# A change to a kernel

A Trainium2 kernel in raw Bass. Each change is traced through the code before it is run; then its result is given, and at the end why.

## The inputs

From the reference program:

~~~python
D_MODEL = 1024
BATCH = 1
SEQ = 256
DEPTH = 2
POOL_WINDOWS = (2, 4, 8, 16)
POOL_GROUP = 128
POOL_WIDTH = POOL_GROUP * len(POOL_WINDOWS)
ATTN_HEADS = 8
HEAD_DIM = 64
ATTN_WIDTH = ATTN_HEADS * HEAD_DIM
MOBA_BLOCK = 256
MOBA_TOPK = 3
Q_CHUNK = 64
RNN_BLOCKS = 10
RNN_BLOCK = 128
RNN_WIDTH = RNN_BLOCKS * RNN_BLOCK
RNN_CONV = 4
RG_C = 8.0
D_FF = 2816
FFN_CONV = 3
EPS = 1e-6
NEG_INF = -1e30
N_EVEN = (DEPTH + 1) // 2
N_ODD = DEPTH // 2
N_MIXERS = 2
N_SSD_LAYERS = (DEPTH + N_MIXERS - 1) // N_MIXERS
N_MLA_LAYERS = DEPTH // N_MIXERS
N_SUBLAYERS = 3
FFN_RES_WEIGHT = 0.5
NORM_EPS = 1e-6
SSD_EXPAND = 2
D_INNER = SSD_EXPAND * D_MODEL
SSD_HEAD_DIM = 64
SSD_HEADS = D_INNER // SSD_HEAD_DIM
SSD_GROUPS = 8
SSD_HEADS_PER_GROUP = SSD_HEADS // SSD_GROUPS
SSD_STATE = 128
SSD_CONV = 5
SSD_CHUNK = 128
SSD_CONV_CH = D_INNER + 2 * SSD_GROUPS * SSD_STATE
SSD_IN = D_INNER + SSD_CONV_CH + 2 * SSD_HEADS
SSD_NORM_GROUP = D_INNER // SSD_GROUPS
MLA_HEADS = 16
def setup_inputs(seed=0):
    out = dict(first_inputs(seed))
    for name, value in second_inputs(seed + 1).items():
        if name != "x":
            out[name + "_2"] = value
    return out
def setup_inputs(seed=0):
    import zlib
    import numpy as np
    out = dict(_drawn_inputs(seed))
    spreads = {}
    factors = {'pa_q_gain': 4.872,
     'pa_k_gain': 5.288,
     'rg_conv_b': 2.82,
     'rg_b_a': 8.0,
     'rg_b_x': 8.0,
     'ffn_conv_b': 4.939,
     'ssd_conv_b_2': 7.462,
     'ssd_d_2': 8.0,
     'ssd_norm_g_2': 3.054,
     'mla_q_norm_g_2': 8.0,
     'mla_kv_norm_g_2': 7.453,
     'mla_q_head_g_2': 8.0,
     'mla_k_head_g_2': 8.0}
    for name, (base, spread) in spreads.items():
        noise = np.random.default_rng([zlib.crc32(name.encode()), seed]).standard_normal(out[name].shape)
        drawn = base * np.exp(spread * noise) if base else spread * noise
        out[name] = jnp.asarray(drawn.astype(out[name].dtype))
    for name, factor in factors.items():
        out[name] = (out[name] * factor).astype(out[name].dtype)
    return out
~~~

## The kernel

This version passes the check below. Parts that the changes do not touch are left out, as marked.

~~~python
from contextlib import ExitStack
import numpy as np
import concourse.bass as bass
from concourse import mybir
F32 = mybir.dt.float32
F32R = mybir.dt.float32r
I32 = mybir.dt.int32
BF16 = mybir.dt.bfloat16
ALU = mybir.AluOpType
ACT = mybir.ActivationFunctionType
AX = mybir.AxisListType
P = 128
T = 256
D = 1024
KD = D // P
# ... lines 16 to 18 left out
RAW = 4
SPLIT = 2
HALF = SLAB // 2
RNN = 10
HEADS1, HD1 = 8, 64
SSD_H, SSD_G = 32, 8
MLA_H = 16
EPS = 1e-6
# ... lines 27 to 34 left out
N0, _n = {}, 0
for _name, _s in STAGES:
    N0[_name] = _n
# ... lines 38 to 59 left out
COL, _c = {}, 0
# ... lines 61 to 67 left out
    COL[_name] = _c
    _c += _s
NPAR = _c
CON, _c = {}, 0
# ... lines 72 to 74 left out
    CON[_name] = _c
    _c += _s
NCON = _c
# ... lines 78 to 93 left out
    def link(self, ins):
        self.wait(self.put(ins))
# ... lines 96 to 102 left out
def build(nc, x, slabs, par, con, tab, small, cvec, pos, wmod, out):
    with ExitStack() as ctx:
# ... lines 105 to 114 left out
        XH = sb("XH", [P, KD, T], F32R)
        XL = sb("XL", [P, KD, T], F32R)
        hh_at = (nc.sbuf_base + 31) // 32 * 32
        HH = sb("HH", [P, KF, T], F32R)
        hl_at = (nc.sbuf_base + 31) // 32 * 32
        HL = sb("HL", [P, KF, T], F32R)
        A1 = sb("A1", [P, 16, T])
        A2 = sb("A2", [P, 16, T])
        S = sb("S", [P, 4096])
        PAR = sb("PAR", [P, NPAR])
        CN = sb("CN", [P, NCON])
# ... lines 126 to 129 left out
        MOD = sb("MOD", [P, 2 * 72])
        MG = sb("MG", [P, 2 * 24])
        GT = sb("GT", [P, 2 * 24])
        R = sb("R", [P, 2 * T])
        c4 = sb("c4", [P, 4 * RNN])
        tiny = sb("tiny", [P, 256])
        zero = sb("zero", [1, P], BF16)
        CS = sb("CS", [P, T])
# ... lines 138 to 149 left out
        QH = over("QH", [P, MLA_H, T], F32, hh_at)
        KH = over("KH", [P, MLA_H, T], F32, hl_at)
        SW = A2[:, 0:12, :].rearrange("p a (b c) -> p (a b) c", c=P)
        INV = A2[:, 12:16, :]
        DIST = A1[:, 8:10, :].rearrange("p a t -> p (a t)")
        VT1 = A1[:, 10:14, :].rearrange("p (k a) t -> p k (a t)", k=2)
        VT2 = A2[:, 0:8, :].rearrange("p (k a) t -> p k (a t)", k=2)
        KPS, KR = A2[:, 8, :], A2[:, 9, :]
        PAD = 16
        UP = over("UP", [P, 3, 4, PAD + T], F32, hh_at)
        VRAW = over("VRAW", [P, 4, T], F32, hl_at)
        CAT1 = over("CAT1", [P, KD, T], F32, hl_at + 4 * T * 4)
        bank = [ctx.enter_context(nc.psum_tensor(f"bank{b}", [P, 512], F32)) for b in range(8)]
        names = """par_loaded late_loaded hi_ready lo_ready slab_used even_evacuated odd_evacuated
            x_ready h_ready pair_summed resid_ready squares_ready squares_folded sum_ready norm_ready
            diag_ready spread_ready scaled_ready xh_ready lin_ready gelu_ready first_queries vec_steps act_steps pool_steps
            identr_ready cond_ready cond_loaded mod_summed mod_taken mod_ready zero_ready
            angle_ready table_ready decay_z decay_u decay_l c4_ready
            qk_squares qk_sum qk_var qk_norm v_kept v_turned vt_ready pooled pool_mixed pool_kept
            cat_hi scores_ready shift_ready exp_ready prob_ready turn_ready turned_ready
            head_ready head_kept
            ri_ready it_ready ix_ready rg_exp rg_arg rg_root
# ... lines 172 to 179 stand in the diff
        mod_loaded = [sem(f"mod_loaded{k}") for k in range(2)]
        evacuated = (q["even_evacuated"], q["odd_evacuated"])
        block = ctx.enter_context(nc.Block())
        def col(name, k=0, i=None, step=0):
            at = COL[name] + k
            return PAR[:, at:at + 1] if i is None else PAR[:, bass.ds(i * step + at, 1)]
        def col_span(name, w, k=0):
            return PAR[:, COL[name] + k:COL[name] + k + w]
        def con_mat(name, w=P):
            return CN[:, CON[name]:CON[name] + w]
        ident, ones = con_mat("ident"), con_mat("ones")
        def up_count(name, s):
            return evacuated[s % 2], (EV0, OD0)[s % 2][name] + s // 2 + 1
        @block.sync
        def _(sp):
            sp.dma_start(X[:], x).then_inc(q["par_loaded"], 16)
            sp.dma_start(CN[:], con).then_inc(q["par_loaded"], 16)
            sp.dma_start(PAR[:], par).then_inc(q["par_loaded"], 16)
            def load(k, n, i=None):
                sp.wait_ge(q["lo_ready"], plus(2 * (n - RAW + 1), i, 2 * RAW))
                src = slabs[n] if i is None else slabs[i * RAW + n]
                sp.dma_start(raw[:, k, :], src).then_inc(raw_loaded[k], 16)
# ... lines 202 to 214 left out
        def _(pe):
            mm = nc.tensor.matmul
# ... lines 217 to 269 left out
            def down_stage(stage, before=None):
                pe.wait_ge(q["h_ready"], HID[stage] + 1)
                for b in range(4, 8):
                    mm(bank[b][:, 0:2], zero[:, :], zero[:, 0:2], start=True, stop=False,
                       skip_group_check=True)
# ... lines 275 to 309 left out
            def attention(done, heads, query, key, value, pairs):
                def scores(h):
                    if h >= 2:
                        pe.wait_ge(q["exp_ready"], done + h - 1)
                    for j in range(2):
                        last = mm(bank[h % 2][:, j * T:(j + 1) * T], query(h, j), key(h),
                                  start=(j == 0), stop=(j == 1), skip_group_check=True)
                    last.then_inc(q["scores_ready"], 1)
                def turn(h):
                    pe.wait_ge(q["prob_ready"], done + h + 1)
                    if h >= 2:
                        pe.wait_ge(q["turned_ready"], done + h - 1)
                    for k in range(2):
                        for j in range(2):
                            at = (h % 2) * 512 + j * T + k * P
                            last = nc.tensor.transpose(bank[2 + h % 2][:, k * T + j * P:k * T + (j + 1) * P],
                                                       S[:, at:at + P], ident)
                    last.then_inc(q["turn_ready"], 1)
                def output(h):
                    pe.wait_ge(q["turned_ready"], done + h + 1)
                    pair, row = h // 2, h % 2 * 64
                    if row == 0 and pair >= 2:
                        pe.wait_ge(q["head_kept"], pairs + pair - 1)
                    for k in range(2):
                        at = 1024 + (h % 2) * 512 + k * T
                        last = mm(bank[4 + pair % 2][row:row + 64, 0:T], value(h, k),
                                  S[:, at:at + T], start=(k == 0), stop=(k == 1), skip_group_check=True)
                    last.then_inc(q["head_ready"], 1)
                scores(0)
                scores(1)
                for h in range(heads):
                    if h + 2 < heads:
                        scores(h + 2)
                    turn(h)
                    if h:
                        output(h - 1)
                output(heads - 1)
# ... lines 347 to 368 left out
            for g in range(4):
                last = mm(bank[6 + g // 2][:, g % 2 * T:(g % 2 + 1) * T], SW[:, g, :],
                          UP[:, 0, g, PAD:PAD + T], start=(g % 2 == 0), stop=(g % 2 == 1),
                          skip_group_check=True)
# ... lines 373 to 378 left out
            def gates(s):
# ... lines 380 to 383 left out
                mm(bank[4 + s % 2][:, 0:T], SW[:, 4 + s, :], S[:, at:at + T], start=True, stop=False,
                   skip_group_check=True)
# ... lines 386 to 404 left out
            def ssd_between(s):
# ... lines 406 to 410 left out
                if s == 22:
                    pe.wait_ge(q["exponents_ready"], 1)
                    pe.wait_ge(q["xs_turned"], 8)
                    for v in range(4):
                        src = S[0:64, 2048 + (v // 2) * T + v % 2 * P:2048 + (v // 2) * T + v % 2 * P + P]
# ... lines 416 to 453 left out
            for h in range(SSD_H):
# ... lines 455 to 464 left out
                for j in range(2):
                    last = mm(bank[6 + pair % 2][row:row + 64, 0:T], XST[:, j, pair, row:row + 64],
                              MT[:, h % 2, j, :], start=(j == 0), stop=(j == 1), skip_group_check=True)
                last.then_inc(q["y_ready"], 1)
            group_sums(SSD_G - 1, 6).then_inc(q["ysum_ready"], 1)
            def spread(g):
# ... lines 471 to 473 left out
                mm(bank[g % 4][:, 0:T], ones, A2[:, g, :], start=True, stop=True).then_inc(q["yspread_ready"], 1)
# ... lines 475 to 478 left out
            up_stage("g01_up", 8)
            down_stage("g01_down")
            norm()
            up_stage("g10_up", 9)
            down_stage("g10_down")
# ... lines 484 to 507 stand in the diff
                    if m % 2 == 0:
                        pe.wait_ge(q["lo_ready"], 2 * n + m // 2 + 1)
                        if s >= 2:
                            pe.wait_ge(q["mq_kept"], 2 * s + m // 2 - 3)
                    for kt in range(3):
                        last = three(bank[s % 2 * 2 + m // 2][:, m % 2 * T:(m % 2 + 1) * T], n, 4 * m + kt,
                                     XH[:, kt, :], XL[:, kt, :], start=(m % 2 == 0 and kt == 0))
                    if m == 1:
                        last.then_inc(q["first_queries"], 1)
                last.then_inc(q["slab_used"], 1)
                if s:
                    mq_sum(2 * s - 2)
                    mq_sum(2 * s - 1)
            mq_sum(6)
# ... lines 522 to 533 stand in the diff
                    if m % 4 == 0:
                        pe.wait_ge(q["lo_ready"], 2 * n + m // 4 + 1)
                    if m % 2 == 0:
# ... lines 537 to 559 stand in the diff
                      lambda h, j: QH[:, h, j * P:(j + 1) * P],
                      lambda h: KH[:, h, :],
                      lambda h, k: VT2[:, k, h * 64:(h + 1) * 64], HEADS1 // 2)
            up_stage("mla_out", 12)
            norm(6)
            up_stage("g11_up", 13)
            down_stage("g11_down")
        @block.scalar
        def _(act):
            f = nc.scalar.activation
            def split_hi(n, i=None):
# ... lines 571 to 575 left out
                for h in range(2):
                    at = slice(h * HALF, (h + 1) * HALF)
                    f(hi[:, n % SPLIT, at], raw[:, n % RAW, at], ACT.Copy).then_inc(q["hi_ready"], 1)
# ... lines 579 to 589 left out
            def norm(stage, layer=0, shift=None, bank_of_sums=3, then=None):
# ... lines 591 to 593 left out
                for m, w in ((0, 2), (2, 2), (4, 2), (6, 1), (7, 1)):
                    if k:
                        act.wait_ge(q["resid_ready"], 8 * (k - 1) + m + w)
                    f(S[:, m * T:(m + w) * T], X[:, m:m + w, :].rearrange("p a t -> p (a t)"),
                      ACT.Square).then_inc(q["squares_ready"], w)
                act.wait_ge(q["sum_ready"], k + 1)
                f(tiny[:, 52:54], bank[bank_of_sums][:, 0:2], ACT.Sqrt, scale=1.0 / D,
                  bias=tiny[:, 59:60]).then_inc(q["norm_ready"], 1)
                split_hi(N0[stage] + 1)
                for kt in range(KD):
                    act.wait_ge(q["scaled_ready"], 8 * k + kt + 1)
                    if shift is None:
                        f(XH[:, kt, :], S[:, kt * T:(kt + 1) * T], ACT.Copy).then_inc(q["xh_ready"], 1)
                    else:
                        f(XH[:, kt, :], S[:, kt * T:(kt + 1) * T], ACT.Identity,
                          bias=MOD[:, 72 * layer + shift + kt:72 * layer + shift + kt + 1]).then_inc(q["xh_ready"], 1)
                if then is not None:
                    f(tiny[:, 61:62], tiny[:, 60:61], then)
            def conv_ffn(stage, layer):
                def pair(p, i=None):
                    b = p % 2
                    for side in range(2):
# ... lines 616 to 620 left out
                        for m in range(2):
                            k = 2 * p + m + 22 * side
                            last = f(S[:, b * 1024 + side * 512 + m * T:b * 1024 + side * 512 + (m + 1) * T],
                                     bank[n % 4][:, m * T:(m + 1) * T], ACT.Identity,
                                     scale=col(f"fconv{layer}", 88 + k, i, 4),
                                     bias=col(f"fconvb{layer}", k, i, 4))
# ... lines 627 to 637 left out
            def gated_ffn(stage):
                def pair(p, i=None):
                    b = p % 2
                    n = N0[stage] + 2 * p
# ... lines 642 to 645 left out
                    f(S[:, 2048 + b * 512:2560 + b * 512], bank[n % 4][:, :],
                      ACT.Silu).then_inc(evacuated[0], 1)
# ... lines 648 to 653 left out
                pair(10)
            def attention(done, heads, scale, scores, cat, pairs):
                def exps(h):
                    act.wait_ge(q["shift_ready"], done + h + 1)
                    if h >= 2:
# ... lines 659 to 665 stand in the diff
                def keep_pair(p):
                    act.wait_ge(q["head_ready"], done + 2 * p + 2)
                    f(cat(p), bank[4 + p % 2][:, 0:T], ACT.Copy).then_inc(q["head_kept"], 1)
                exps(0)
                for h in range(heads):
                    if h + 1 < heads:
                        exps(h + 1)
                    act.wait_ge(q["turn_ready"], done + h + 1)
                    if h >= 2:
                        act.wait_ge(q["head_ready"], done + h - 1)
                    at = 1024 + h % 2 * 512
                    f(S[:, at:at + 512], bank[2 + h % 2][:, :], ACT.Copy).then_inc(q["turned_ready"], 1)
                    if h % 2 and h >= 3:
                        keep_pair((h - 3) // 2)
                keep_pair(heads // 2 - 1)
            cats = [0]
            def cat_hi(cat):
                cats[0] += 1
                for k in range(4):
                    last = f(XH[:, 2 * k:2 * k + 2, :], cat[:, 2 * k:2 * k + 2, :], ACT.Copy)
# ... lines 686 to 692 left out
            for s in range(8):
                split_hi(s + 2)
                act.wait_ge(q["slab_used"], s + 1)
                if s < 2:
                    if s == 0:
                        act.wait_ge(q["pool_steps"], 1)
                    f(UP[:, 0, 2 * s:2 * s + 2, PAD:PAD + T],
                      bank[s % 4][:, :].rearrange("p (a t) -> p a t", a=2), ACT.Copy).then_inc(evacuated[s % 2], 1)
                elif s < 6:
                    f(S[:, (s - 2) * 512:(s - 1) * 512], bank[s % 4][:, :],
                      ACT.Square).then_inc(q["qk_squares"], 1)
                else:
                    f(VRAW[:, 2 * (s - 6):2 * (s - 5), :],
                      bank[s % 4][:, :].rearrange("p (a t) -> p a t", a=2), ACT.Copy).then_inc(evacuated[s % 2], 1)
                if 3 <= s <= 6:
                    at = 2048 + (s - 3) * 512
                    act.wait_ge(q["qk_var"], s - 2)
                    f(S[:, at:at + 512], S[:, at:at + 512], ACT.Sqrt).then_inc(q["qk_norm"], 1)
            act.wait_ge(q["v_turned"], 1)
# ... lines 712 to 718 stand in the diff
            for g in range(4):
                last = f(CAT1[:, g, :], bank[6 + g // 2][:, g % 2 * T:(g % 2 + 1) * T], ACT.Copy,
                         scale=col("pool_scale", g))
            last.then_inc(q["act_steps"], 1)
            act.wait_ge(q["act_steps"], 1)
            act.wait_ge(q["head_kept"], 4)
            cat_hi(CAT1)
            for s in range(3):
                split_hi(N0["pa_out"] + s + 2)
            norm("f0_up", bank_of_sums=6, then=ACT.Gelu_apprx_tanh)
            conv_ffn("f0_up", 0)
            def softplus_1():
                f(tiny[:, 20:30], col_span("lam", 10), ACT.Abs).then_inc(q["act_steps"], 1)
                act.wait_ge(q["act_steps"], 2)
                f(tiny[:, 20:30], tiny[:, 20:30], ACT.Exp, scale=-1.0).then_inc(q["decay_z"], 1)
                f(tiny[:, 50:51], col("a_log"), ACT.Exp).then_inc(q["decay_z"], 1)
            def softplus_2():
                act.wait_ge(q["decay_u"], 1)
                f(tiny[:, 40:50], tiny[:, 30:40], ACT.Ln).then_inc(q["decay_l"], 1)
            down_stage("f0_down", {3: softplus_1, 4: softplus_2})
            norm("rg_in", then=ACT.Gelu_apprx_tanh)
            def gate_tanhs(s):
                act.wait_ge(q["ri_ready"], s + 1)
                f(A1[:, s, :], bank[4 + s % 2][:, 0:T], ACT.Tanh, scale=0.5,
                  bias=c4[:, 2 * RNN + s:2 * RNN + s + 1])
                f(S[:, 512 + s % 2 * T:512 + (s % 2 + 1) * T], bank[4 + s % 2][:, T:2 * T], ACT.Tanh,
                  scale=0.5, bias=c4[:, 3 * RNN + s:3 * RNN + s + 1]).then_inc(q["it_ready"], 1)
            act.wait_ge(q["c4_ready"], 1)
            for s in range(RNN):
# ... lines 748 to 753 left out
                f(S[:, s % 2 * T:(s % 2 + 1) * T], bank[n % 4][:, T:2 * T], ACT.Identity,
                  scale=col("rconv", 30 + s), bias=col("rconvb", s)).then_inc(q["lin_ready"], 1)
# ... lines 756 to 759 left out
            for s in range(RNN):
                at = 1024 + s * T
                f(S[:, at:at + T], A1[:, s, :], ACT.Tanh, scale=c4[:, s:s + 1],
                  bias=c4[:, s:s + 1]).then_inc(q["act_steps"], 1)
                act.wait_ge(q["act_steps"], 2 + RNN + s + 1)
                f(A1[:, s, :], A1[:, s, :], ACT.Exp, scale=c4[:, RNN + s:RNN + s + 1],
                  bias=c4[:, RNN + s:RNN + s + 1]).then_inc(q["rg_exp"], 1)
# ... lines 767 to 788 left out
            for s in range(25):
# ... lines 790 to 792 left out
                if s < 16:
                    if s >= 2:
                        act.wait_ge(q["silu_ready"], s - 1)
                    for m in range(2):
                        last = f(S[:, s % 2 * 512 + m * T:s % 2 * 512 + (m + 1) * T],
                                 bank[n % 4][:, m * T:(m + 1) * T], ACT.Identity,
                                 scale=col("sconv", 64 + 2 * s + m), bias=col("sconvb", 2 * s + m))
# ... lines 800 to 802 left out
                elif s == 16:
                    ssd_silu(15)
                    f(S[0:64, 2048:2304], bank[n % 4][0:64, 0:T], ACT.Identity,
                      bias=PAR[0:64, COL["dt_bias"]:COL["dt_bias"] + 1]).then_inc(evacuated[0], 1)
                else:
                    f(A1[:, 2 * (s - 17):2 * (s - 16), :],
                      bank[n % 4][:, :].rearrange("p (a t) -> p a t", a=2), ACT.Silu).then_inc(evacuated[s % 2], 1)
                if s == 17:
                    act.wait_ge(evacuated[0], EV0["ssd_in"] + 9)
                    f(S[0:64, 2304:2560], S[0:64, 2048:2304], ACT.Abs).then_inc(q["act_steps"], 1)
                    act.wait_ge(q["act_steps"], 2 + 2 * RNN + 1)
                    f(S[0:64, 2304:2560], S[0:64, 2304:2560], ACT.Exp, scale=-1.0).then_inc(q["dt_z"], 1)
# ... lines 815 to 818 left out
            def group_squares(g):
                act.wait_ge(q["yz_ready"], 2 * g + 2)
                f(S[:, g % 2 * 512:(g % 2 + 1) * 512].rearrange("p (a t) -> p a t", a=2),
                  A1[:, 2 * g:2 * g + 2, :], ACT.Square).then_inc(q["ysq_ready"], 1)
            for h in range(SSD_H):
# ... lines 824 to 830 left out
                f(E[:, 2:6:3, :], bank[b + 1][:, T:2 * T].rearrange("p (a t) -> p a t", a=2), ACT.Exp,
                  bias=cols[:, 3, 32 + h:33 + h]).then_inc(q["decay_made"], 1)
                act.wait_ge(q["decay_made"], h + 1)
                f(E[:, 1, :], E[:, 1, :], ACT.Copy, scale=cols[:, 0, h:h + 1])
                f(E[:, 2, :], E[:, 2, :], ACT.Copy, scale=cols[:, 1, 32 + h:33 + h]).then_inc(q["decay_ready"], 1)
# ... lines 836 to 838 left out
            f(tiny[:, 61:62], tiny[:, 60:61], ACT.Sqrt)
            act.wait_ge(q["ysum_kept"], 1)
            f(tiny[:, 80:96], tiny[:, 64:80], ACT.Sqrt, scale=1.0 / 256, bias=tiny[:, 59:60]).then_inc(q["yroot_ready"], 1)
            for g in range(SSD_G):
                act.wait_ge(q["yn_ready"], g + 1)
                f(HH[:, 2 * g:2 * g + 2, :], A1[:, 2 * g:2 * g + 2, :], ACT.Copy).then_inc(q["yh_ready"], 1)
# ... lines 845 to 850 left out
            gated_ffn("g10_up")
            down_stage("g10_down")
            norm("mla_in", 1, 24)
            for s in range(3):
                n = N0["mla_in"] + s
# ... lines 856 to 873 stand in the diff
                    split_hi(n + 2)
                    act.wait_ge(q["first_queries"], u // 2 + 1)
# ... lines 876 to 911 stand in the diff
            cat_hi(A1)
            for s in range(3):
                split_hi(N0["mla_out"] + s + 2)
            norm("g11_up", 1, 48, 6, ACT.Silu)
            gated_ffn("g11_up")
            down_stage("g11_down")
        @block.vector
        def _(dve):
            v = nc.vector
            step = Steps(dve, q["vec_steps"])
            stt = v.scalar_tensor_tensor
            def two(ap, a=2):
                return ap.rearrange("p (a t) -> p a t", a=a)
            def split_lo(n, i=None, halves=(0, 1)):
                if n >= NSLABS:
                    return
                for h in halves:
                    dve.wait_ge(q["hi_ready"], plus(2 * n + h + 1, i, 8))
                    at = slice(h * HALF, (h + 1) * HALF)
                    v.tensor_tensor(lo[:, n % SPLIT, at], raw[:, n % RAW, at],
                                    hi[:, n % SPLIT, at].bitcast(F32), ALU.subtract).then_inc(q["lo_ready"], 1)
# ... lines 933 to 1025 left out
            def hidden(buf, stage, p, i=None, made=None):
                at = 2 * p
                hh, hl = ((HH[:, at:at + 2, :], HL[:, at:at + 2, :]) if i is None else
# ... lines 1029 to 1032 left out
            def conv_ffn(stage, layer, gelus):
                def pair(p, i=None):
                    b = p % 2
                    for side in range(2):
# ... lines 1037 to 1052 left out
                        last.then_inc(evacuated[side], 1)
# ... lines 1054 to 1067 left out
            def gated_ffn(stage):
                def gated_pair(p, i=None):
                    b = p % 2
                    n = N0[stage] + 2 * p
                    split_lo(n + 2, i)
                    split_lo(n + 3, i)
# ... lines 1074 to 1081 left out
                    hh, hl = ((HH[:, at:at + 2, :], HL[:, at:at + 2, :]) if i is None else
                              (HH[:, bass.ds(i * 4 + at, 2), :], HL[:, bass.ds(i * 4 + at, 2), :]))
                    v.tensor_copy(hh, two(buf)).then_inc(evacuated[1], 1)
                    e, val = up_count(stage, 2 * p + 1)
                    dve.wait_ge(e, plus(val, i, 2))
                    v.tensor_tensor(hl, two(buf), hh.bitcast(F32), ALU.subtract).then_inc(q["h_ready"], 1)
                gated_pair(0)
                gated_pair(1)
                with dve.Fori(0, 4) as i:
                    step.enter(i, 2)
                    gated_pair(2, i)
# ... lines 1093 to 1099 stand in the diff
                        s = two(bank[h % 2][:, :])
                    else:
                        if h >= 2:
                            dve.wait_ge(q["turn_ready"], done + h - 1)
                        buf = S[:, h % 2 * 512:h % 2 * 512 + 512]
                        step.link(stt(out=buf, in0=DIST, scalar=slopes[h] / scale, in1=bank[h % 2][:, :],
                                      op0=ALU.mult, op1=ALU.add))
# ... lines 1107 to 1113 stand in the diff
                        maxima(h + 1)
                    t = tiny[:, h % 2 * 8:h % 2 * 8 + 8]
                    dve.wait_ge(q["exp_ready"], done + h + 1)
                    step.link(v.reciprocal(t[:, 6:8], t[:, 4:6]))
                    for j in range(2):
                        at = h % 2 * 512 + j * T
                        last = v.tensor_scalar(S[:, at:at + T], S[:, at:at + T], t[:, 6 + j:7 + j], None,
                                               ALU.mult)
                    last.then_inc(q["prob_ready"], 1)
            cats = [0]
            def cat_lo(cat):
                for k in range(4):
                    dve.wait_ge(q["cat_hi"], 4 * cats[0] + k + 1)
                    v.tensor_tensor(XL[:, 2 * k:2 * k + 2, :], cat[:, 2 * k:2 * k + 2, :],
                                    XH[:, 2 * k:2 * k + 2, :].bitcast(F32), ALU.subtract).then_inc(q["x_ready"], 2)
                cats[0] += 1
            def log1p_rest(z, u, lg, tmp, y, out_):
                step.link(v.tensor_scalar(tmp, u, 1.0, None, ALU.is_equal))
                step.link(stt(out=u, in0=u, scalar=-1.0, in1=tmp, op0=ALU.add, op1=ALU.add))
                step.link(v.reciprocal(u, u))
# ... lines 1134 to 1136 left out
                return stt(out=out_, in0=y, scalar=0.0, in1=lg, op0=ALU.max, op1=ALU.add)
# ... lines 1138 to 1143 left out
            v.tensor_copy(maskr[:, :], CN[:, CON["mask_f"]:CON["mask_f"] + 2 * P]).then_inc(q["identr_ready"], 1)
# ... lines 1145 to 1147 left out
            def head_norm(s):
                at = 2048 + (s - 2) * 512
                dve.wait_ge(q["qk_norm"], s - 1)
                stt(out=A1[:, 2 * (s - 2):2 * (s - 1), :], in0=two(bank[s][:, :] if s < 4 else bank[s - 4][:, :]),
                    scalar=col("q_gain" if s < 4 else "k_gain"), in1=two(S[:, at:at + 512]),
                    op0=ALU.mult, op1=ALU.mult).then_inc(evacuated[s % 2], 1)
# ... lines 1154 to 1245 left out
            for s in range(25):
                n = N0["ssd_in"] + s
                split_lo(n + 2)
                if s < 16:
                    dve.wait_ge(q["lin_ready"], LIN["ssd_in"] + s + 1)
                    marks = [0, 0]
                    for k, d in ((0, 2), (1, 1), (3, -1), (4, -2)):
                        for m in range(2):
                            base = s % 2 * 512 + m * T
                            src = bank[n % 4][:, m * T:(m + 1) * T]
                            if d > 0:
                                zt, src = S[:, base + d:base + T], src[:, 0:T - d]
                            else:
                                zt, src = S[:, base:base + T + d], src[:, -d:T]
# ... lines 1260 to 1301 left out
            for h in range(SSD_H):
# ... lines 1303 to 1317 left out
                v.tensor_tensor(MT[:, h % 2], E[:, 0:4, :].rearrange("p (j a) t -> p j (a t)", j=2),
                                two(bank[g % 2][:, :]), ALU.mult).then_inc(q["mt_ready"], 1)
# ... lines 1320 to 1323 left out
            v.tensor_copy(tiny[:, 78:80], bank[6][:, T:T + 2]).then_inc(q["ysum_kept"], 1)
# ... lines 1325 to 1331 left out
            def group_rest(g):
                dve.wait_ge(q["yh_ready"], g + 1)
                v.tensor_tensor(HL[:, 2 * g:2 * g + 2, :], A1[:, 2 * g:2 * g + 2, :],
                                HH[:, 2 * g:2 * g + 2, :].bitcast(F32), ALU.subtract).then_inc(q["h_ready"], 1)
            diagonal(0)
            diagonal(1)
            for g in range(SSD_G):
# ... lines 1339 to 1341 left out
                for k in (2 * g, 2 * g + 1):
                    last = stt(out=A1[:, k, :], in0=A1[:, k, :], scalar=col("snorm", k), in1=bank[g % 4][:, 0:T],
# ... lines 1344 to 1354 left out
            residual("g01_down", 16)
            norm("g10_up", 24, 72)
            gated_ffn("g10_up")
            down_stage("g10_down")
            residual("g10_down", 24)
# ... lines 1360 to 1416 stand in the diff
            gated_ffn("g11_up")
            down_stage("g11_down")
            residual("g11_down", 40, more=False)
        @block.gpsimd
        def _(pool):
# ... lines 1422 to 1426 left out
            pool.dma_start(A2[:, 0:12, :].rearrange("p a t -> p (a t)"), small).then_inc(q["late_loaded"], 16)
            pool.dma_start(A2[:, 12:16, :].rearrange("p a t -> p (a t)"), tab[:, 0:4 * T]).then_inc(q["late_loaded"], 16)
# ... lines 1429 to 1431 left out
            for e in evacuated:
                pool.wait_ge(e, 1)
            src = UP[:, 0]
            for lvl in range(4):
                w = 1 << lvl
                dst = UP[:, 1 + lvl % 2]
                prev = src if lvl == 0 else UP[:, 1 + (lvl - 1) % 2]
# ... lines 1439 to 1450 left out
            def unit(k, n, i, layer, load):
# ... lines 1452 to 1454 left out
                half = D // 2
# ... lines 1456 to 1462 left out
                if load:
                    pool.wait_ge(q["mod_summed"], plus(n + 1, i, 2))
                    src = wmod[n + 2] if i is None else wmod[i * 2 + (n + 2)]
# ... lines 1466 to 1490 left out
def _constants():
# ... lines 1492 to 1511 left out
    rows = np.arange(T).reshape(2, P).T
# ... lines 1513 to 1517 left out
def _layout(i):
# ... lines 1519 to 1550 left out
    def rows(a):
# ... lines 1552 to 1589 left out
~~~

## The check

Each version is built for the chip and then run in the instruction-level simulator with its race detector on. The run must end, and the outputs must be finite and agree with the reference within bounds. A version can fail by a data race, a semaphore race, a deadlock, NaN or inf, wrong values, a read of memory that it has not written, or a refusal by the build. The simulator fills memory that was never written with NaN and refuses most reads of bytes that still belong to an earlier tile.

## Change 1, to the kernel above

~~~diff
--- before.py
+++ after.py
@@ -172,8 +172,8 @@
             silu_ready dt_kept dt_z dt_u dt_log exponents_ready xs_turn xs_turned
             col_turn cols_ready cb_ready expo_ready decay_ready mt_ready y_ready yz_ready
             ysq_ready ysum_ready ysum_kept yroot_ready ydiag_ready yspread_ready yn_ready yh_ready decay_made
-            lat_kept lat_sum lat_var lat_root lat_scaled lat_hi pe_scaled rope_summed rope_kept
-            mq_kept mq_sum mq_var mq_root mq_ready mk_kept mk_sum mk_var mk_root mk_ready
+            lat_kept lat_sum lat_root lat_hi pe_scaled rope_summed
+            mq_kept mq_sum mq_var mq_root mq_ready mk_kept mk_sum mk_var mk_root mk_diag mk_spread mk_ready
             mv_turn mv_turned out_stored""".split()
         q = {name: sem(name) for name in names}
         raw_loaded = [sem(f"raw_loaded{k}") for k in range(RAW)]
@@ -484,24 +484,32 @@
             norm()
             up_stage("mla_in", 10)
             pe.wait_ge(q["lat_kept"], 3)
-            for k in range(3):
-                mm(bank[4][:, 0:T], ones, S[:, k * T:(k + 1) * T], start=(k == 0), stop=False,
-                   skip_group_check=True)
-            for k in range(3, 5):
-                mm(bank[4][:, T:2 * T], ones, S[:, k * T:(k + 1) * T], start=False, stop=False,
-                   skip_group_check=True)
-            mm(bank[5][:, 0:T], con_mat("rope_rows"), S[:, 5 * T:6 * T], start=True,
-               stop=True).then_inc(q["lat_sum"], 1)
+            for c, tiles in ((0, (0, 1, 2)), (2, (3, 4))):
+                for j in range(2):
+                    for k in tiles:
+                        mm(bank[4][:, c + j:c + j + 1], S[:, k * T + j * P:k * T + (j + 1) * P], ones[:, 0:1],
+                           start=(c == 0 and j == 0 and k == 0), stop=False, skip_group_check=True)
+            for j in range(2):
+                mm(bank[4][:, 4 + j:5 + j], A2[64:96, 8, j * P:(j + 1) * P],
+                   CN[64:96, CON["ones"]:CON["ones"] + 1], start=False, stop=False, skip_group_check=True)
+            for k in (3, 4):
+                last = mm(bank[5][:, 0:T], ones, S[:, k * T:(k + 1) * T], start=(k == 3), stop=(k == 4))
+            last.then_inc(q["lat_sum"], 1)
             pe.wait_ge(q["pe_scaled"], 1)
             mm(bank[6][:, 0:T], con_mat("rope_sum"), A1[:, 5, :], start=True,
                stop=True).then_inc(q["rope_summed"], 1)
             pe.wait_ge(q["x_ready"], 88)
+            def head_sums(b, at, u, rows, c):
+                for hh in range(2):
+                    for j in range(2):
+                        last = mm(bank[b][:, c + 2 * hh + j:c + 2 * hh + j + 1],
+                                  S[0:rows, at + hh * T + j * P:at + hh * T + (j + 1) * P],
+                                  CN[0:rows, CON["ones"]:CON["ones"] + 1],
+                                  start=(c == 0 and hh == 0 and j == 0), stop=False, skip_group_check=True)
+                return last
             def mq_sum(u):
                 pe.wait_ge(q["mq_kept"], u + 1)
-                if u >= 2:
-                    pe.wait_ge(q["mq_ready"], u - 1)
-                mm(bank[4 + u % 2][:, :], con_mat("rows96"), S[:, u % 2 * 512:u % 2 * 512 + 512],
-                   start=True, stop=True).then_inc(q["mq_sum"], 1)
+                head_sums(7, u % 2 * 512, u, 96, 4 * u).then_inc(q["mq_sum"], 1)
             for s in range(4):
                 n = N0["mla_uq"] + s
                 for m in range(4):
@@ -522,12 +530,15 @@
             mq_sum(7)
             def mk_sum(u):
                 pe.wait_ge(q["mk_kept"], u + 1)
+                last = head_sums(4 + u // 4, u % 4 * 512, u, 64, 4 * (u % 4))
+                if u % 4 == 3:
+                    last.then_inc(q["mk_sum"], 1)
+            def mk_spread(u):
+                pe.wait_ge(q["mk_diag"], u + 1)
                 if u >= 2:
-                    pe.wait_ge(q["mk_var"], u - 1)
-                else:
-                    pe.wait_ge(q["mq_ready"], 8)
-                mm(bank[4 + u % 2][:, :], CN[0:64, CON["ones"]:CON["ones"] + P],
-                   S[0:64, u % 2 * 512:u % 2 * 512 + 512], start=True, stop=True).then_inc(q["mk_sum"], 1)
+                    pe.wait_ge(q["mk_ready"], u - 1)
+                mm(bank[6 + u % 2][:, :], ones, S[:, 2048 + u % 2 * 512:2560 + u % 2 * 512], start=True,
+                   stop=True).then_inc(q["mk_spread"], 1)
             for s in range(2):
                 n = N0["mla_ukv"] + s
                 for m in range(8):
@@ -537,23 +548,26 @@
                         if s == 0:
                             pe.wait_ge(q["mq_kept"], 5 + m // 2)
                         else:
-                            pe.wait_ge(q["mk_ready"], m // 2 + 1)
+                            pe.wait_ge(q["mk_kept"], m // 2 + 1)
                     for kt in range(2):
                         last = three(bank[m // 2][:, m % 2 * T:(m % 2 + 1) * T], n, 2 * m + kt,
                                      XH[:, 3 + kt, :], XL[:, 3 + kt, :], start=(m % 2 == 0 and kt == 0))
+                    if m % 2 and s:
+                        mk_sum(m // 2)
                 last.then_inc(q["slab_used"], 1)
-                for u in range(4):
-                    mk_sum(4 * s + u)
+            for u in range(4):
+                mk_spread(u)
+            for u in range(4, 8):
+                mk_sum(u)
             for r in range(4):
                 j, half = r % 2, r // 2
-                if r >= 2:
-                    pe.wait_ge(q["mv_turned"], r - 1)
-                pe.wait_ge(q["mk_kept"], 4 * half + 4)
                 for v in range(8):
-                    last = nc.tensor.transpose(bank[6 + r % 2][:, v * 64:(v + 1) * 64],
+                    last = nc.tensor.transpose(bank[r][:, v * 64:(v + 1) * 64],
                                                A1[64:P, 8 * half + v, j * P:(j + 1) * P],
                                                CN[64:P, CON["ident"] + 64:CON["ident"] + P])
                 last.then_inc(q["mv_turn"], 1)
+            for u in range(4, 8):
+                mk_spread(u)
             pe.wait_ge(q["mv_turned"], 4)
             pe.wait_ge(q["mk_ready"], 8)
             attention(HEADS1, MLA_H,
@@ -659,7 +673,7 @@
                         act.wait_ge(q["turn_ready"], done + h - 1)
                     for j in range(2):
                         at = h % 2 * 512 + j * T
-                        last = f(S[:, at:at + T], scores(h, j), ACT.Exp, scale=scale,
+                        last = f(S[:, at:at + T], scores(h, j), ACT.Exp, scale=scale(h, j),
                                  bias=tiny[:, h % 2 * 8 + 2 + j:h % 2 * 8 + 3 + j],
                                  accum_out=tiny[:, h % 2 * 8 + 4 + j:h % 2 * 8 + 5 + j])
                     last.then_inc(q["exp_ready"], 1)
@@ -712,7 +726,7 @@
             for j in range(2):
                 last = f(VT1[:, j, :], bank[2 + j][:, :], ACT.Copy)
             last.then_inc(q["vt_ready"], 1)
-            attention(0, HEADS1, HD1 ** -0.5,
+            attention(0, HEADS1, lambda h, j: HD1 ** -0.5,
                       lambda h, j: S[:, h % 2 * 512 + j * T:h % 2 * 512 + (j + 1) * T],
                       lambda p: CAT1[:, 4 + p, :], 0)
             act.wait_ge(q["pool_mixed"], 1)
@@ -856,18 +870,24 @@
                 split_hi(n + 2)
                 act.wait_ge(q["slab_used"], n + 1)
                 two = bank[n % 4][:, :].rearrange("p (a t) -> p a t", a=2)
-                f(A1[:, 2 * s:2 * s + 2, :], two, ACT.Copy).then_inc(evacuated[s % 2], 1)
-                f(S[:, 2 * s * T:2 * (s + 1) * T].rearrange("p (a t) -> p a t", a=2), two,
-                  ACT.Square).then_inc(q["lat_kept"], 1)
-            act.wait_ge(q["lat_var"], 1)
-            f(R[:, :], R[:, :], ACT.Sqrt).then_inc(q["lat_root"], 1)
-            for k in range(5):
-                act.wait_ge(q["lat_scaled"], k + 1)
-                f(XH[:, k, :], A1[:, k, :], ACT.Copy).then_inc(q["lat_hi"], 1)
-            def mq_root(u):
-                act.wait_ge(q["mq_var"], u + 1)
-                at = 2048 + u % 2 * 512
-                f(S[:, at:at + 512], S[:, at:at + 512], ACT.Sqrt).then_inc(q["mq_root"], 1)
+                for t in (2 * s, 2 * s + 1):
+                    g = col("mqn", t) if t < 3 else col("mkn", t - 3) if t < 5 else col("mkh")
+                    last = f(A1[:, t, :], two[:, t % 2, :], ACT.Copy, scale=g)
+                last.then_inc(evacuated[s % 2], 1)
+                if s < 2:
+                    last = f(S[:, 2 * s * T:2 * (s + 1) * T].rearrange("p (a t) -> p a t", a=2), two, ACT.Square)
+                else:
+                    f(S[:, 4 * T:5 * T], two[:, 0, :], ACT.Square)
+                    last = f(KPS, two[:, 1, :], ACT.Square)
+                last.then_inc(q["lat_kept"], 1)
+            act.wait_ge(q["lat_kept"], 3)
+            for t in range(5):
+                f(XH[:, t, :], A1[:, t, :], ACT.Copy).then_inc(q["lat_hi"], 1)
+            act.wait_ge(q["lat_sum"], 1)
+            f(tiny[:, 116:118], bank[4][:, 0:2], ACT.Sqrt, scale=1.0 / 384, bias=tiny[:, 59:60])
+            f(tiny[:, 118:120], bank[4][:, 2:4], ACT.Sqrt, scale=1.0 / 256, bias=tiny[:, 59:60])
+            f(R[64:P, 0:T], bank[5][64:P, 0:T], ACT.Sqrt, scale=1.0 / 256,
+              bias=tiny[64:P, 59:60]).then_inc(q["lat_root"], 1)
             for u in range(8):
                 n = N0["mla_uq"] + u // 2
                 if u % 2 == 0:
@@ -876,36 +896,35 @@
                 else:
                     act.wait_ge(q["slab_used"], n + 1)
                 if u >= 2:
-                    mq_root(u - 2)
+                    act.wait_ge(q["mq_sum"], u - 1)
                     act.wait_ge(q["mq_ready"], u - 1)
                 src = bank[u // 2 % 2 * 2 + u % 2]
                 f(S[:, u % 2 * 512:u % 2 * 512 + 512], src[:, :], ACT.Square)
                 f(S[:, 1024 + u % 2 * 512:1536 + u % 2 * 512], src[:, :], ACT.Copy,
                   scale=col("mqh")).then_inc(q["mq_kept"], 1)
-            mq_root(6)
-            mq_root(7)
-            def mk_root(u):
-                act.wait_ge(q["mk_var"], u + 1)
-                at = 2048 + u % 2 * 512
-                f(S[:, at:at + 512], S[:, at:at + 512], ACT.Sqrt).then_inc(q["mk_root"], 1)
+            act.wait_ge(q["mq_var"], 1)
+            f(tiny[:, 160:192], tiny[:, 128:160], ACT.Sqrt, bias=tiny[:, 59:60]).then_inc(q["mq_root"], 1)
+            act.wait_ge(q["mq_ready"], 8)
             for u in range(8):
                 n = N0["mla_ukv"] + u // 4
-                if u:
-                    mk_root(u - 1)
                 if u % 4 == 0:
                     split_hi(n + 2)
                     act.wait_ge(q["slab_used"], n + 1)
-                if u == 0:
-                    act.wait_ge(q["mq_sum"], 8)
-                if u >= 2:
-                    act.wait_ge(q["mk_sum"], u - 1)
+                if u == 4:
+                    act.wait_ge(q["mk_sum"], 1)
                 src = bank[u % 4]
-                f(S[0:64, u % 2 * 512:u % 2 * 512 + 512], src[0:64, :], ACT.Square)
+                f(S[0:64, u % 4 * 512:u % 4 * 512 + 512], src[0:64, :], ACT.Square)
+                f(KH[0:64, 2 * u:2 * u + 2, :], src[0:64, :].rearrange("p (a t) -> p a t", a=2), ACT.Copy,
+                  scale=PAR[0:64, COL["mkh"]:COL["mkh"] + 1])
                 f(A1[64:P, 2 * u:2 * u + 2, :], src[64:P, :].rearrange("p (a t) -> p a t", a=2),
                   ACT.Copy).then_inc(q["mk_kept"], 1)
-            mk_root(7)
+                if u % 4 == 3:
+                    s = u // 4
+                    act.wait_ge(q["mk_var"], s + 1)
+                    f(tiny[:, 224 + 16 * s:240 + 16 * s], tiny[:, 192 + 16 * s:208 + 16 * s], ACT.Sqrt,
+                      bias=tiny[:, 59:60]).then_inc(q["mk_root"], 1)
             act.wait_ge(q["mk_ready"], 8)
-            attention(HEADS1, MLA_H, 96 ** -0.5,
+            attention(HEADS1, MLA_H, lambda h, j: tiny[:, 160 + 2 * h + j:161 + 2 * h + j],
                       lambda h, j: bank[h % 2][:, j * T:(j + 1) * T],
                       lambda p: A1[:, p, :], HEADS1 // 2)
             act.wait_ge(q["head_kept"], 12)
@@ -1093,7 +1112,7 @@
                     gated_pair(3, i)
                     step.leave(4)
                 gated_pair(10)
-            def attention(done, heads, scale, slopes=None):
+            def attention(done, heads, scale=None, slopes=None):
                 def maxima(h):
                     dve.wait_ge(q["scores_ready"], done + h + 1)
                     if slopes is None:
@@ -1107,7 +1126,11 @@
                         s = two(buf)
                     t = tiny[:, h % 2 * 8:h % 2 * 8 + 8]
                     step.link(v.tensor_reduce(t[:, 0:2], s, AX.X, ALU.max))
-                    v.tensor_scalar(t[:, 2:4], t[:, 0:2], -scale, None, ALU.mult).then_inc(q["shift_ready"], 1)
+                    if scale is None:
+                        stt(out=t[:, 2:4], in0=t[:, 0:2], scalar=-1.0, in1=tiny[:, 160 + 2 * h:162 + 2 * h],
+                            op0=ALU.mult, op1=ALU.mult).then_inc(q["shift_ready"], 1)
+                    else:
+                        v.tensor_scalar(t[:, 2:4], t[:, 0:2], -scale, None, ALU.mult).then_inc(q["shift_ready"], 1)
                 maxima(0)
                 for h in range(heads):
                     if h + 1 < heads:
@@ -1360,57 +1383,73 @@
             norm("mla_in", 32, 96)
             for s in range(3):
                 split_lo(N0["mla_in"] + s + 2)
-            dve.wait_ge(q["lat_sum"], 1)
-            v.tensor_scalar(R[:, 0:T], bank[4][:, 0:T], 1.0 / 384, EPS, ALU.mult, ALU.add)
-            step.link(v.tensor_scalar(R[:, T:2 * T], bank[4][:, T:2 * T], 1.0 / 256, EPS, ALU.mult, ALU.add))
-            v.reciprocal(R[:, :], R[:, :]).then_inc(q["lat_var"], 1)
-            step.link(v.tensor_copy(KPS, bank[5][:, 0:T]))
-            v5 = A1[:, 5, :]
-            step.link(v.tensor_scalar(v5, v5, col("mkh"), None, ALU.mult))
-            v.tensor_tensor(v5, v5, CS[:, :], ALU.mult).then_inc(q["pe_scaled"], 1)
-            dve.wait_ge(q["lat_root"], 1)
-            for k in range(5):
-                g = col("mqn", k) if k < 3 else col("mkn", k - 3)
-                rr = R[:, 0:T] if k < 3 else R[:, T:2 * T]
-                stt(out=A1[:, k, :], in0=A1[:, k, :], scalar=g, in1=rr, op0=ALU.mult,
-                    op1=ALU.mult).then_inc(q["lat_scaled"], 1)
             for k in range(5):
                 dve.wait_ge(q["lat_hi"], k + 1)
                 v.tensor_tensor(XL[:, k, :], A1[:, k, :], XH[:, k, :].bitcast(F32),
                                 ALU.subtract).then_inc(q["x_ready"], 1 if k < 4 else 4)
+            v5 = A1[:, 5, :]
+            v.tensor_tensor(v5, v5, CS[:, :], ALU.mult).then_inc(q["pe_scaled"], 1)
+            dve.wait_ge(q["lat_root"], 1)
+            v.tensor_scalar(tiny[:, 112:114], bank[4][:, 4:6], 1.0 / 96, None, ALU.mult)
+            step.link(v.reciprocal(tiny[:, 120:124], tiny[:, 116:120]))
+            step.link(stt(out=tiny[:, 124:128], in0=tiny[:, 120:124], scalar=1.0 / 96, in1=tiny[:, 120:124],
+                          op0=ALU.mult, op1=ALU.mult))
             dve.wait_ge(q["rope_summed"], 1)
-            step.link(v.tensor_copy(KR[64:P, :], bank[6][64:P, 0:T]))
+            step.link(v.tensor_tensor(KR[64:P, :], bank[6][64:P, 0:T], R[64:P, 0:T], ALU.mult))
             def over_two(ap):
                 return ap.rearrange("p (a t) -> p a t", a=1).to_broadcast([ap.shape[0], 2, T])
             for u in range(8):
                 if u % 2 == 0:
                     split_lo(N0["mla_uq"] + u // 2 + 2)
-                r = S[:, 2048 + u % 2 * 512:2560 + u % 2 * 512]
                 t = S[:, 1024 + u % 2 * 512:1536 + u % 2 * 512]
-                dve.wait_ge(q["mq_sum"], u + 1)
-                step.link(v.tensor_scalar(r, bank[4 + u % 2][:, :], 1.0 / 96, EPS, ALU.mult, ALU.add))
-                v.reciprocal(r, r).then_inc(q["mq_var"], 1)
-                step.link(v.tensor_tensor(two(t), two(t), over_two(CS[:, :]), ALU.mult))
-                dve.wait_ge(q["mq_root"], u + 1)
-                v.tensor_tensor(QH[:, 2 * u:2 * u + 2, :], two(t), two(r), ALU.mult).then_inc(q["mq_ready"], 1)
-            for u in range(8):
-                if u % 4 == 0:
-                    split_lo(N0["mla_ukv"] + u // 4 + 2)
-                r = S[:, 2048 + u % 2 * 512:2560 + u % 2 * 512]
-                dve.wait_ge(q["mk_sum"], u + 1)
-                step.link(v.tensor_tensor(two(r), two(bank[4 + u % 2][:, :]), over_two(KPS), ALU.add))
-                step.link(v.tensor_scalar(r, r, 1.0 / 96, EPS, ALU.mult, ALU.add))
-                v.reciprocal(r, r).then_inc(q["mk_var"], 1)
-                dve.wait_ge(q["mk_root"], u + 1)
-                stt(out=KH[0:64, 2 * u:2 * u + 2, :], in0=two(bank[u % 4][0:64, :]),
-                    scalar=PAR[0:64, COL["mkh"]:COL["mkh"] + 1], in1=two(r[0:64, :]), op0=ALU.mult, op1=ALU.mult)
-                v.tensor_tensor(KH[64:P, 2 * u:2 * u + 2, :], over_two(KR[64:P, :]), two(r[64:P, :]),
-                                ALU.mult).then_inc(q["mk_ready"], 1)
+                dve.wait_ge(q["mq_kept"], u + 1)
+                v.tensor_tensor(QH[:, 2 * u:2 * u + 2, :], two(t), over_two(CS[:, :]), ALU.mult).then_inc(q["mq_ready"], 1)
+            def per_head(at, n):
+                return tiny[:, at:at + 2].rearrange("p (a t) -> p a t", a=1).to_broadcast([P, n, 2])
+            def heads_of(ap, n):
+                return ap.rearrange("p (a t) -> p a t", a=n)
+            raw_q, fac_q = tiny[:, 128:160], tiny[:, 160:192]
+            dve.wait_ge(q["mq_sum"], 8)
+            v.tensor_tensor(heads_of(raw_q, 16), heads_of(bank[7][:, 0:32], 16), per_head(124, 16),
+                            ALU.mult).then_inc(q["mq_var"], 1)
+            dve.wait_ge(q["mq_root"], 1)
+            step.link(v.reciprocal(raw_q, fac_q))
+            step.link(stt(out=heads_of(fac_q, 16), in0=heads_of(raw_q, 16), scalar=96 ** -0.5,
+                          in1=per_head(120, 16), op0=ALU.mult, op1=ALU.mult))
+            def key_diagonal(u):
+                if u >= 2:
+                    dve.wait_ge(q["mk_spread"], u - 1)
+                for k in range(4):
+                    at = 224 + 4 * u + k
+                    last = v.tensor_scalar(S[:, 2048 + u % 2 * 512 + k * P:2048 + u % 2 * 512 + (k + 1) * P],
+                                           ident, tiny[:, at:at + 1], None, ALU.mult)
+                last.then_inc(q["mk_diag"], 1)
+            for s in range(2):
+                split_lo(N0["mla_ukv"] + s + 2)
+                raw_k, fac_k = tiny[:, 192 + 16 * s:208 + 16 * s], tiny[:, 224 + 16 * s:240 + 16 * s]
+                dve.wait_ge(q["mk_sum"], s + 1)
+                step.link(v.tensor_tensor(heads_of(raw_k, 8), heads_of(bank[4 + s][:, 0:16], 8), per_head(126, 8),
+                                          ALU.mult))
+                v.tensor_tensor(heads_of(raw_k, 8), heads_of(raw_k, 8), per_head(112, 8),
+                                ALU.add).then_inc(q["mk_var"], 1)
+                dve.wait_ge(q["mk_root"], s + 1)
+                step.link(v.reciprocal(raw_k, fac_k))
+                step.link(v.tensor_tensor(heads_of(fac_k, 8), heads_of(raw_k, 8), per_head(122, 8), ALU.mult))
+                key_diagonal(4 * s)
+                for u in range(4 * s, 4 * s + 4):
+                    if u % 4 < 3:
+                        key_diagonal(u + 1)
+                    dve.wait_ge(q["mk_spread"], u + 1)
+                    low = KH[0:64, 2 * u:2 * u + 2, :]
+                    v.tensor_tensor(low, low, two(bank[6 + u % 2][0:64, :]), ALU.mult)
+                    v.tensor_tensor(KH[64:P, 2 * u:2 * u + 2, :], over_two(KR[64:P, :]),
+                                    two(bank[6 + u % 2][64:P, :]), ALU.mult).then_inc(q["mk_ready"], 1)
             for r in range(4):
                 j, half = r % 2, r // 2
                 dve.wait_ge(q["mv_turn"], r + 1)
-                v.tensor_copy(VT2[:, j, half * 512:(half + 1) * 512], bank[6 + r % 2][:, :]).then_inc(q["mv_turned"], 1)
-            attention(HEADS1, MLA_H, 96 ** -0.5)
+                v.tensor_scalar(VT2[:, j, half * 512:(half + 1) * 512], bank[r][:, :], tiny[:, 122 + j:123 + j],
+                                None, ALU.mult).then_inc(q["mv_turned"], 1)
+            attention(HEADS1, MLA_H)
             cat_lo(A1)
             residual("mla_out", 32)
             norm("g11_up", 40, 120)
~~~

### Trace

1. The hunks, in order.
 - Names: `lat_var`, `lat_scaled`, `rope_kept` go; `mk_diag`, `mk_spread` come.
 - PE latent: per-token column sums in bank 4 columns 0..5, broadcast kv sum in bank 5, `rope_sum` still in bank 6.
 - PE queries: `head_sums` into bank 7, columns 4u..4u+3.
 - PE keys: sums in banks 4 and 5, `mk_spread` in banks 6 and 7, value transposes in banks 0..3.
 - ACT: `scale(h, j)`; gains applied on evacuation; squares in S and KPS; roots in tiny 116..119, R[64:P], tiny 160..191 and 224..255; KH[0:64] written here.
 - DVE: factors in tiny 112..255, diagonals in S[2048:3072], KH multiplied in place, VT2 scaled by `tiny[:, 122 + j]`.

2. Algebra. `tiny[:, 120:124]` is 1/rms for q (120, 121) and kv (122, 123); `124:128` is its square over 96. Query: raw sum × r²/96, ACT adds EPS and takes the root, then `fac_q` = 1/root × 96^-0.5 × r. That equals the norm of the normalised latent's projection. The removed 96^-0.5 in attention is inside `fac_q`. Key: raw × r²/96 + pe/96 + EPS; KH low rows take 1/root × r. The rope rows must not take r: `KR` is multiplied by R, the kv rms, which cancels it. The values take r per token. The algebra closes.

3. Indices. `head_sums` writes column 4u+2hh+j, that is 2h+j with h=2u+hh. `scale(h, j)` reads 160+2h+j; last is h=15, j=1, column 191. Score partitions are the 128 queries of block j, so a [P,1] scale is right. The maximum is scaled by -`fac_q`, which is positive, so max stays max. Keys: at=224+4u+k, u=7, k=3 gives 255, inside tiny's 256. Diagonal k lands in columns k*P of the bank, which is head hh, block j: matching `two(bank)`.

4. Bits in bank 4. Only c=0, j=0, k=0 has `start`. The Trainium skill's PSUM page says this clears the bits of the whole bank over the written quadrants; M is 128, so all four. Every later column first overwrites, then adds. Bank 7 starts only at u=0, bank 4 again at u=0, bank 5 at u=4 (c=0). Do the rows 64:96 products conflict with the full-height ones? Both operands start at partition 64, a legal row position, and the K=128 products occupy those same rows; matmuls start and complete in program order by the TensorE page. Closed.

5. Latent ordering. PE waits `lat_kept` 3; the third increment sits on the KPS square, the last ACT write. XH copies wait `lat_kept` 3, and `slab_used` for s=2 has ended the projection's reads of XH. A1[:, 5] is multiplied by DVE after `lat_hi` 5, later on ACT than its write. DVE reads bank 4 columns 4..5 and R after `lat_root`, whose ACT chain waited `lat_sum`, so PE and ACT are finished with bank 4. XL increments still total 8, so `x_ready` 88 stands. S[0:1280] is reused by ACT only after `lat_sum`.

6. Queries. u=0, 1: ACT fills S[0:512], S[512:1024] and S[1024:2048]. u=2 waits `mq_sum` 1 and `mq_ready` 1, covering both S halves it overwrites. PE issues `mq_sum(0)` after s=1's products, which carry no `mq_kept` wait; s=2 waits 1 then 2. u=7 waits `mq_sum` 6 and `mq_ready` 6. No cycle. DVE needs only `mq_kept` for QH, and reads bank 7 after `mq_sum` 8, when nothing more is written there until `mk_spread(1)`, behind `mk_diag` 2 on DVE.

7. Keys, first half. ACT waits `mq_var` (hence `mq_sum` 8) and `mq_ready` 8, so S[0:2048] is free. u=0..3 write S[0:64, u*512..], KH and A1, `mk_kept` 1..4. PE s=1 waits `mk_kept` m//2+1 before reusing a bank, and `mk_kept` sits on the last reader. `mk_sum(0..3)` follow; the increment on u=3 makes `mk_sum` 1. ACT after u=3 waits `mk_var` 1: DVE needs slab N0+2's hi (split at ACT u=0) and `mk_sum` 1, both reachable. `last.then_inc(q["slab_used"], 1)` comes after `mk_sum(3)`, but `last` there is the outer product; `mk_sum` has its own local.

8. Spreads. DVE issues diagonals 0 and 1, then waits `mk_spread` 1; PE gives it on `mk_diag` 1. Diagonal 2 waits `mk_spread` 1, spread 2 waits `mk_ready` 1; u=3 ends at spread 4. PE then runs `mk_sum(4..7)`, needing `mk_kept` 5..8: ACT u=4 has `mk_root` 1 behind it, waits `slab_used` (given before the spreads) and `mk_sum` 1, which frees S[0:2048]. ACT u=7 waits `mk_var` 2; DVE needs `mk_sum` 2 from PE's u=7. Then transposes, then spreads 4..7: u=4 waits `mk_ready` 3 for bank 6. No engine waits on something behind itself.

9. Transposes into banks 0..3: the removed waits `mk_kept` and `mv_turned` went. `mk_sum(7)` waited `mk_kept` 8 earlier in PE's queue, so A1 is complete and ACT has left all four banks. Each r has its own bank, so no reuse wait is needed. Attention's scores write bank 0 only after `mv_turned` 4.

10. KH[0:64] is now written by ACT and then rewritten in place by DVE. Is ACT's u=7 ahead of DVE's u=7? DVE waits `mk_spread` 8, behind `mk_diag`, `mk_root` 2, issued by ACT after its u=7. PE reads KH after `mk_ready` 8. Closed.

11. Operands. Each DVE `tensor_tensor` has at most one PSUM input. Half-height operands start at 64 throughout. ACT.Copy with a pointer scale already occurs (`pool_scale`). Bank 7's unfinished group followed by a checked `start=True` matches the former use of bank 4. Links follow every DVE write that the next op reads; `tiny[:, 112:114]` precedes several linked ops.

12. Unseen: other users of tiny 112..255, and A2[:, 8] earlier; the printed uses of tiny stay at or below 95. Nothing printed breaks. The riskiest new access is the in-place KH product, closed by `dve.wait_ge(q["mk_spread"], u + 1)`; next is the S reuse at u=4, closed by `act.wait_ge(q["mk_sum"], 1)`. The forecast is a pass.

Verdict before the run: it passes the check (chance of passing: 83 in 100).

### Result

The version passed the check.

## Why change 1 passed

A near version failed with a data race:

~~~text
RaceCondition: Single-core race (core 0)
WRITE(XH) without proper synchronization with prior op READ(XH) which is PE instruction #11454, but this WRITE is only synchronized with PE instructions through #11405.
Prior Instruction I-9157 :  PE Matmult wait:S[lo_ready]>=455 out=[dt.float32@bank3_set:[[512, 128], [1, 256]]] in=[dt.float32r@XH_set:[[2048, 128], [1, 256]], dt.float32r@hi_set+2048:[[4096, 128], [1, 128]]] start_tensor_calc=True stop_tensor_calc=False tile_size=(128, 128) tile_position=(0, 0) 
[cut]
~~~

From that version to this one (the hunks that bear on the fault; 2 others are left out):

~~~diff
--- before.py
+++ after.py
@@ -880,8 +881,7 @@
                     last = f(KPS, two[:, 1, :], ACT.Square)
                 last.then_inc(q["lat_kept"], 1)
-                act.wait_ge(q["lat_kept"], s + 1)
-                for t in (2 * s, 2 * s + 1):
-                    if t < 5:
-                        f(XH[:, t, :], A1[:, t, :], ACT.Copy).then_inc(q["lat_hi"], 1)
+            act.wait_ge(q["lat_kept"], 3)
+            for t in range(5):
+                f(XH[:, t, :], A1[:, t, :], ACT.Copy).then_inc(q["lat_hi"], 1)
             act.wait_ge(q["lat_sum"], 1)
             f(tiny[:, 116:118], bank[4][:, 0:2], ACT.Sqrt, scale=1.0 / 384, bias=tiny[:, 59:60])
@@ -1384,14 +1384,12 @@
             for s in range(3):
                 split_lo(N0["mla_in"] + s + 2)
-                for k in (2 * s, 2 * s + 1):
-                    if k < 5:
-                        dve.wait_ge(q["lat_hi"], k + 1)
-                        v.tensor_tensor(XL[:, k, :], A1[:, k, :], XH[:, k, :].bitcast(F32),
-                                        ALU.subtract).then_inc(q["x_ready"], 1 if k < 4 else 4)
+            for k in range(5):
+                dve.wait_ge(q["lat_hi"], k + 1)
+                v.tensor_tensor(XL[:, k, :], A1[:, k, :], XH[:, k, :].bitcast(F32),
+                                ALU.subtract).then_inc(q["x_ready"], 1 if k < 4 else 4)
             v5 = A1[:, 5, :]
             v.tensor_tensor(v5, v5, CS[:, :], ALU.mult).then_inc(q["pe_scaled"], 1)
-            dve.wait_ge(q["lat_sum"], 1)
+            dve.wait_ge(q["lat_root"], 1)
             v.tensor_scalar(tiny[:, 112:114], bank[4][:, 4:6], 1.0 / 96, None, ALU.mult)
-            dve.wait_ge(q["lat_root"], 1)
             step.link(v.reciprocal(tiny[:, 120:124], tiny[:, 116:120]))
             step.link(stt(out=tiny[:, 124:128], in0=tiny[:, 120:124], scalar=1.0 / 96, in1=tiny[:, 120:124],
~~~

The easiest break was the in-place reuse of `XH`. The `mla_in` projection reads `XH` for all three slabs, and ACT then overwrites `XH[:, t, :]` with the latents.

The loop `for t in range(5):` now stands after the `s` loop. It is therefore behind ACT's third `act.wait_ge(q["slab_used"], n + 1)`, which follows the PE's last read of `XH`. `act.wait_ge(q["lat_kept"], 3)` orders ACT's own `A1` writes before the copies read them. DVE's `XL` writes come behind `lat_hi`, so they inherit the same order.

The near version put the `XH` copies inside the `s` loop, behind only the `slab_used` wait of slab s and `act.wait_ge(q["lat_kept"], s + 1)`, which counts ACT's own writes. With slab s finished, ACT overwrote tiles that later slabs still had to read. The message says so: a WRITE(XH) against PE read #11454, synchronised only through #11405, 49 PE instructions short. The printed prior matmul waits `lo_ready` >= 455 and writes bank3, which fits slab index 227 (2 × 227 + 1; 227 mod 4 = 3), likely a later `mla_in` slab. `XL` had the same fault, but the message shows only `XH`.

The deciding rule comes from code and message: a write to a shared buffer needs a wait covering the other engine's last read of it.

On a chip. No chip run of this version is shown, and a pass in the simulator leaves that open.

The trace in hindsight. The forecast was right. Step 5 decided it: "`slab_used` for s=2 has ended the projection's reads of XH", exactly what the near version lacked, though step 12 ranked the KH product as riskiest instead.

Step 11 is false in "Half-height operands start at 64 throughout": `KH[0:64, 2 * u:2 * u + 2, :]`, `S[0:64, ...]` and `bank[6 + u % 2][0:64, :]` start at 0. The one DVE product among them, `KH[0:64]` times the bank, still pairs operands with equal starts; `S[0:64, ...]` is written by ACT and read by the PE.

The recounted indices hold: tiny 191 and 255, `x_ready` total 8, `mq_sum` 6 at u=7. The pass settles, for the simulator only, step 12's doubt about unseen users of tiny and `A2[:, 8]`. Step 5 leans on `up_stage`, whose body is left out.

To carry over. When a stage overwrites its own input buffer per slab, and later slabs still have to read what is overwritten, check that the first overwrite waits for the last slab's reads on the other engine, and not only for the slab just evacuated.
